# A change to a kernel

A Trainium2 kernel in raw Bass. Each change is traced through the code before it is run; then its result is given, and at the end why.

## The inputs

From the reference program:

~~~python
D_MODEL = 2048
BATCH = 1
SEQ = 256
DEPTH = 2
DEC_BATCH = 8
DEC_SEQ = 1
PAST_LEN = 2048
PAGE_SIZE = 128
HEAD_DIM = 128
BRANCH_W = D_MODEL // 4
N_HEADS = BRANCH_W // HEAD_DIM
N_BRANCH = 5
CONV_W = 4
CONV_DIM = 4 * BRANCH_W
CHUNK = 64
QBLOCK = 64
DSA_TOPK = 256
IDX_HEADS = 8
IDX_DIM = 64
LRU_C = 8.0
ROPE_THETA = 10000.0
N_MEM = 256
LN_EPS = 1e-5
NORM_EPS = 1e-6
DEEPNORM_ALPHA = (2 * DEPTH) ** 0.25
DEEPNORM_BETA = (8 * DEPTH) ** -0.25
IN_SPLITS = (CONV_DIM, BRANCH_W, N_HEADS, N_HEADS,
             BRANCH_W, BRANCH_W, BRANCH_W, BRANCH_W, IDX_HEADS * IDX_DIM, IDX_DIM, IDX_HEADS,
             BRANCH_W, BRANCH_W, BRANCH_W, BRANCH_W,
             BRANCH_W,
             BRANCH_W, BRANCH_W,
             N_BRANCH * D_MODEL)
N_IN = sum(IN_SPLITS)
kernel_name = 'hybrid_gdn_dsa_retnet_rglru_step'
~~~

The reference program's inputs, by name, type and shape:

~~~text
x_prompt: float32 [1, 256, 2048]
x_sample: float32 [8, 1, 2048]
cache_conv: float32 [2, 8, 3, 2048]
cache_dsa_k: float32 [2, 160, 128, 4, 128]
cache_dsa_v: float32 [2, 160, 128, 4, 128]
cache_dsa_idx_k: float32 [2, 160, 128, 64]
cache_mem_k: float32 [2, 8, 256, 4, 128]
cache_mem_v: float32 [2, 8, 256, 4, 128]
state_gdn: float32 [2, 8, 4, 128, 128]
state_ret: float32 [2, 8, 4, 128, 128]
state_lru: float32 [2, 8, 512]
page_table: int32 [8, 16]
mem_prompt: float32 [1, 256, 2048]
w_in: float32 [2, 2048, 19024]
conv_w: float32 [2, 4, 2048]
conv_b: float32 [2, 2048]
gdn_a_log: float32 [2, 4]
gdn_dt_bias: float32 [2, 4]
gdn_norm_w: float32 [2, 128]
lru_lambda: float32 [2, 512]
lru_w_r: float32 [2, 4, 128, 128]
lru_b_r: float32 [2, 512]
lru_w_i: float32 [2, 4, 128, 128]
lru_b_i: float32 [2, 512]
w_mem_kv: float32 [2, 2048, 1024]
w_branch: float32 [2, 5, 512, 2048]
w_out: float32 [2, 2048, 2048]
ln_g: float32 [2, 2048]
ln_b: float32 [2, 2048]
~~~

## The kernel

This version passes the check below. Parts that the changes do not touch are left out, as marked.

~~~python
import math
from contextlib import ExitStack
from itertools import islice
from collections import namedtuple
import numpy as np
import concourse.bass as bass
from concourse import mybir
ALU = mybir.AluOpType
ACT = mybir.ActivationFunctionType
AX = mybir.AxisListType
F32 = mybir.dt.float32
F32R = mybir.dt.float32r
U32 = mybir.dt.uint32
I32 = mybir.dt.int32
P = 128
D = 2048
KC = D // P
# ... lines 18 to 20 left out
DEPTH = 2
NP = 256
NB = 8
T = NP + NB
NMEM = 256
# ... lines 26 to 37 left out
CPS = W // P
SCALE = HD ** -0.5
WSCALE = (IH * ID) ** -0.5
ALPHA = (2 * DEPTH) ** 0.25
# ... lines 42 to 45 left out
GQ, GK, GV, LX, RQ, RK, RV, DQ, DK, DV, DZ, RZ, LZ, IQ, MQ, MZ, GZ = range(17)
COL = {GQ: 0, GK: 512, GV: 1024, LX: 1536, GZ: 2048, DQ: 2568, DK: 3080, DV: 3592, DZ: 4104, IQ: 4616,
       RQ: 5200, RK: 5712, RV: 6224, RZ: 6736, LZ: 7248, MQ: 7760, MZ: 8272}
COL_NARROW, COL_GATE = ((2560, 8), (5128, 72)), 8784
PLACE = {GQ: 0, GK: 1, GV: 2, RQ: 3, DQ: 3, RK: 4, RV: 5, DK: 6, DV: 7, DZ: 8, RZ: 9, LZ: 10, IQ: 11, MQ: 12, GZ: 12,
         MZ: 13, LX: 13}
PLACES = 1 + max(PLACE.values())
HALF = KC // 2
NRING = 4
# ... lines 55 to 61 stand in the diff
        chunks.extend(("in", s, m) for s in slots for m in range(CPS))
    def gates(n, m0=0, m1=KC):
        chunks.extend(("gate", n, m) for m in range(m0, m1))
    chunks.extend(("mem", 0, m) for m in range(2 * CPS))
    project(MQ)
    chunks.extend(("narrow", 0, m) for m in range(2))
# ... lines 68 to 77 left out
LEN = len(plan())
CHUNKS = plan() * DEPTH
RESULTS = [1 + (k == "gate") for k, _, _ in CHUNKS]
FIRST_RESULT = [sum(RESULTS[:i]) for i in range(len(CHUNKS))]
SPLIT = [i for i, (k, _, _) in enumerate(CHUNKS) if k != "mem"]
SPLIT_N = {i: n for n, i in enumerate(SPLIT)}
SPLIT_P = [2 * i + h for i in SPLIT for h in range(2)]
GATES_I = [i for i, (k, _, _) in enumerate(CHUNKS) if k == "gate"]
GATE_N = {i: n for n, i in enumerate(GATES_I)}
def _freed():
    n, out = {"stored": 0, "gate_act": 0, "merged_ok": 0, "out_ok": 0}, []
    for k, _, _ in CHUNKS:
        for s in {"gate": ("gate_act", "merged_ok"), "out": ("out_ok",)}.get(k, ("stored",)):
# ... lines 91 to 113 left out
BEFORE = dict(tables=16, x_T=KC, xh_ok=KC, x_ok=KC)
PER_LAYER = dict(
# ... lines 116 to 118 left out
    vt_mm=8, op_mm=8, mean_mm=1, lru_mm=2, h_mm=1, pidx_mm=2, ln_sum=1, ln_ss=4, params_in=192, tab_in=16,
    ex_ok=4, pT_ok=4, se_ok=2, small_act=2, ik_copied=8, dt_ok=1, conv_act=4, sq=4, rs=4, y_ok=12,
    lru_act=2, lru_a=1, lru_c=1, pidx_rel=2, mh_ok=4, ln_sq=4, ln_rs=1, xh_ok=16, param_cols=1, memT_ok=8,
# ... lines 122 to 125 left out
    h_rows=1, pidx_acc=2, rows_ok=1, ms_ok=4, ln_cen=4, ln_x=16, x_ok=16, rows_out=176, memv_out=16, tail_out=128,
# ... lines 127 to 130 left out
def tables():
# ... lines 132 to 140 left out
    add("ident", eye)
# ... lines 142 to 184 left out
    rows = np.concatenate([e8] * 3 + [np.zeros((8, 8))])
    add("halves", np.concatenate([rows[:, 0:4], rows[:, 4:8]])[0:56])
# ... lines 187 to 211 left out
def trunk(nc, a, o, at, fixed_w):
    n_pool = a.cache_dsa_k.shape[1]
    with ExitStack() as ctx:
        def sb(name, shape, dt=F32):
            return ctx.enter_context(nc.sbuf_tensor(name, shape, dt))
        TMP = 2112
# ... lines 218 to 223 left out
        work = sb("work", [P, TMP + PLACES * CPS * T])
# ... lines 225 to 237 left out
        mb = ctx.enter_context(nc.psum_tensor("mb", [P, 4, 512], F32))
        bb = ctx.enter_context(nc.psum_tensor("bb", [P, 4, 512], F32))
# ... lines 240 to 242 left out
        ident, ones = tb("ident"), tb("ones")
# ... lines 244 to 246 left out
        id8 = ident[0:NB, 0:NB]
        hbase = TMP
        def H(slot):
            b0 = hbase + PLACE[slot] * CPS * T
            return work[:, b0:b0 + CPS * T].rearrange("p (c n) -> p c n", n=T)
        def area(slot, off, n):
            b0 = hbase + PLACE[slot] * CPS * T + off
            return work[:, b0:b0 + n]
        tmpA = work[:, 0:CPS * T].rearrange("p (c n) -> p c n", n=T)
        tmpB = work[:, CPS * T:2 * CPS * T].rearrange("p (c n) -> p c n", n=T)
        tmps = [tmpA, tmpB]
        r1 = area(GV, 0, D)
        r2 = area(MZ, 0, W)
        memrow = area(RK, 0, 2 * D).rearrange("p (t n) -> p t n", t=2)
        memT = area(DZ, 0, KC * NMEM).rearrange("p (c n) -> p c n", n=NMEM)
        xrow = area(GQ, 0, 2 * D).rearrange("p (t n) -> p t n", t=2)
        xsrow = work[0:NB, 0:D]
        pti = merged[:, 0, 0:NB * NPG].bitcast(I32)
        xnew = area(GQ, 0, KC * T).rearrange("p (c n) -> p c n", n=T)
        yrow = area(RK, 0, 2 * D).rearrange("p (t n) -> p t n", t=2)
        ysrow = area(DZ, 0, D)
# ... lines 268 to 274 stand in the diff
        def sm(n, parts=P):
            used[0] += n
            assert used[0] <= 1040
            return small[0:parts, used[0] - n:used[0]]
        abT = sm(T, NB)
        ikw = sm(T, 72)
        cols = sm(2, NB)
# ... lines 282 to 321 left out
        vrow = work[:, 0:2 * W].rearrange("p (t n) -> p t n", t=2)
# ... lines 323 to 334 left out
        bv = work[:, 0:1024].rearrange("p (t n) -> p t n", t=2)
        kzA = work[:, 1024:2048].rearrange("p (t n) -> p t n", t=2)
        rt0, rt1 = heads4(garea(0, 1024)), heads4(garea(1024, 512))
        rv = garea(1536, 1024).rearrange("p (t n) -> p t n", t=2)
        kzC = work[:, 0:1024].rearrange("p (t n) -> p t n", t=2)
# ... lines 340 to 346 left out
        def kq(n):
            return work[:, 512:576].rearrange("p (h b k) -> p h b k", h=NH, b=NB)
        def kq32(h, b):
            c = 512 + 2 * (h * NB + b)
            return work[:, c:c + 32]
        def prod(n):
            return work[:, 576:608]
        def vnew(n):
            return work[:, 608:640].rearrange("p (h b) -> p h b", h=NH)
        khl = work[:, 688:912].rearrange("p (h x) -> p h x", h=NH)
        vhl = work[:, 912:968]
        skrows = work[:, 1056:1312]
        qkb = work[:, 640:672].rearrange("p (h b) -> p h b", h=NH)
        s8 = [work[:, 672 + 8 * i_:680 + 8 * i_] for i_ in range(2)]
# ... lines 361 to 377 left out
        earlier = memkv[:, 9 * WIDE:9 * WIDE + P]
# ... lines 379 to 384 left out
        ids, idsT = work[:, 7 * P:7 * P + NPG], work[0:NPG, 8 * P:9 * P]
        own2 = work[:, 9 * P:11 * P]
        spread = work[0:NPG, 11 * P:13 * P].rearrange("p (t h x) -> p t h x", t=2, x=8)
# ... lines 388 to 397 left out
        names = """tables x_T x_ok pages_ok params_in param_T param_cols mem_T memT_ok half_mm chunk_mm stored
# ... lines 399 to 403 left out
            lg_mm lg_ok ex_ok yc_ok hi_ok lo_ok xh_ok mh_ok ms_ok pr_ok pT_mm pT_ok ov_mm y_e qr_mm qr_ok qb_mm kv_used lt_mm lt_ok lx_ok lp_ok lpt_mm
            lpt_ok sv_mm sy_ok rows_ok rows_out rows_mm rows_copied tab_in gate_act merged_ok out_ok
            ln_sum ln_cen ln_sq ln_ss ln_rs ln_x y_out se_ok mean_ok memv_out tab_id decays_in v_chain a_chain
            cp_out cols_ok yn_ok""".split()
        sem = namedtuple("Semaphores", names)(*[ctx.enter_context(nc.semaphore(n)) for n in names])
# ... lines 409 to 428 left out
        K = [counts(l) for l in range(DEPTH)]
# ... lines 430 to 433 left out
        with nc.Block() as block:
            @block.sync
            def _(sp):
                sp.dma_start(tab[:, 0:P], a.fixed[:, 0:P]).then_inc(sem.tab_id, 16)
                for n in range(4):
                    sp.dma_start(mem_piece(memrow, n), mem_piece(mem_rows, n)).then_inc(mem_in[n], 16)
# ... lines 440 to 443 left out
                for l in range(DEPTH):
                    by_kind, w_branch = weights(l)
                    for i, (kind, x, m) in list(enumerate(CHUNKS))[l * LEN:(l + 1) * LEN]:
                        if kind == "narrow":
                            c0, n = COL_NARROW[m]
                        else:
                            c0 = m * P + (COL[x] if kind == "in" else COL_GATE + BRANCH[x][0] * D if kind == "gate" else 0)
                            n = P
                        w = by_kind.get(kind, by_kind["in"])
                        for h in range(2):
                            p = 2 * i + h
                            if p >= NRING:
                                if CHUNKS[(p - NRING) // 2][0] == "mem":
                                    name, count = spent(p - NRING)
                                    sp.wait_ge(by_name[name], count)
                                else:
                                    sp.wait_ge(sem.lo_ok, lo_count(p - NRING))
                            sp.dma_start(ring[:, p % NRING, :, 0:n], w[:, h * HALF:(h + 1) * HALF, c0:c0 + n])\
                                .then_inc(w_landed[p % NRING], 16)
                        if i == 1:
                            sp.dma_start(tab[:, P:], a.fixed[:, P:]).then_inc(sem.tables, 16)
                        if i == DEPTH * LEN - KC - 4:
                            sp.wait_ge(sem.chunk_mm, products((l + 1) * LEN - 2 * KC - 1) + 1)
                            for dst, src in ((gB, a.ln_g), (bB, a.ln_b)):
                                sp.dma_start(dst, src[l:l + 1, :].rearrange("z d -> (z d)").partition_broadcast(P)).then_inc(sem.tables, 16)
                        if i - 1 in GATE_N:
                            _, n, m = CHUNKS[i - 1]
                            j = GATE_N[i - 1]
                            if j >= 2:
# ... lines 473 to 486 stand in the diff
                def k_steps():
                    for i, (kind, x, m) in enumerate(CHUNKS):
                        l, g = i // LEN, FIRST_RESULT[i]
                        if kind == "mem" and m == 0:
                            pe.wait_ge(sem.memT_ok, K[l].memT_ok + 8)
                        if g >= 4:
# ... lines 493 to 496 left out
                        for q in range(KC):
# ... lines 498 to 512 left out
                            else:
# ... lines 514 to 518 left out
                                if kind == "out" and m == 0 and q % 4 == 0:
                                    pe.wait_ge(sem.ms_ok, K[l].ms_ok + q // 4 + 1)
# ... lines 521 to 542 left out
                def fill(n):
                    for _ in islice(weights, n):
                        pass
                def stream(n=1):
                    planned[0] += n
                    while finished[0] < planned[0]:
                        fill(1)
                def stream_to(i):
                    stream(i - planned[0])
                def bring_memory(l):
                    for t in range(2):
                        for q in range(4):
# ... lines 555 to 557 left out
                            if n >= 4:
                                pe.wait_ge(sem.memT_ok, K[l].memT_ok + n - 3)
                            for c in range(4):
                                mm = pe.transpose(bb[:, n % 4, c * P:(c + 1) * P],
                                                  memrow[:, t, (4 * q + c) * P:(4 * q + c + 1) * P], ident)
                            mm.then_inc(sem.mem_T, 1)
                            if l:
                                fill(4)
# ... lines 566 to 578 stand in the diff
                    base = K[l]
                    def search():
                        pe.matmul(bb[:, 3, 480:481], tb("blk_pages")[0:NB, :], nsc, start=True, stop=True).then_inc(sem.tk_mm, 1)
                        yield
                        for i in range(1 + len(STEPS)):
                            n = STEPS[i - 1][1] if i else 1
# ... lines 585 to 599 left out
                        pe.transpose(bb[:, 1, 0:P], order[:, 0:PAGE], ident).then_inc(sem.tk_mm, 1)
# ... lines 601 to 607 left out
                    for c in range(KC):
                        pe.transpose(bb[:, 0, c * 31:(c + 1) * 31], r1[0:31, c * P:(c + 1) * P], ident[0:31, 0:31])
                    for c in range(CPS):
                        mm = pe.transpose(bb[:, 1, c * 11:(c + 1) * 11], r2[0:11, c * P:(c + 1) * P], ident[0:11, 0:11])
# ... lines 612 to 614 left out
                    def to_rows(src, bank, cols_=(0, P)):
                        c0, c1 = cols_
                        for h in range(NH):
                            mm = pe.transpose(bb[0:c1 - c0, bank, h * P:(h + 1) * P], src[:, h, c0:c1], ident)
                        return mm
                    def attend(n, q, k, v):
                        for t in range(2):
# ... lines 622 to 629 left out
                            for s in range(2):
                                for h in range(NH):
                                    mm = pe.transpose(bb[:, 2 + s, h * P:(h + 1) * P],
                                                      prob(n)[:, h, s * P:(s + 1) * P], ident)
# ... lines 634 to 643 left out
                    def sample_attend(n, qslot):
# ... lines 645 to 659 left out
                        for t in range(2):
                            mm = pe.matmul(bb[0:32, 2, t * P:(t + 1) * P], ls[:, 32 * t:32 * t + 32], ident,
# ... lines 662 to 687 left out
                        pe.transpose(bb[:, 1, 0:P], headrows, ident).then_inc(sem.sv_mm, 1)
# ... lines 689 to 734 left out
                    for j in range(8):
# ... lines 736 to 743 left out
                        for b in range(NB):
                            p0, c0 = 32 * (b % 4), P * (b // 4)
# ... lines 746 to 750 left out
                        for h in range(2):
                            c0 = 16 * j + 8 * h
# ... lines 753 to 756 left out
                    pe.transpose(bb[:, 3, P:2 * P], x1, ident).then_inc(sem.ik_sc, 1)
# ... lines 758 to 763 left out
                    for h in range(NH):
                        b_, c0 = 1 + h // 2, (h % 2) * NP
# ... lines 766 to 802 left out
                    def out_and_state(n, pt0, pt1, v0, v1, kz):
                        for h in range(NH):
                            b_, c0, hs = h // 2, (h % 2) * NP, slice(h * P, (h + 1) * P)
# ... lines 806 to 877 left out
                    def samples_step(n, kslot, qslot, vslot):
# ... lines 879 to 884 left out
                        for h in range(NH):
                            m = NH * n + h
                            pe.wait_ge(stin[h % 2], stin_count(l, m))
                            for b in range(NB):
                                p0, c0 = 32 * (b % 4), P * (b // 4)
# ... lines 890 to 899 left out
                            pe.transpose(bb[0:56, 1, 0:P], vhl, ident).then_inc(sem.vt_mm, 1)
# ... lines 901 to 916 left out
                    for n, s in enumerate((RQ, RK)):
# ... lines 918 to 951 left out
                    for h in range(NH):
                        mm = pe.transpose(bb[0:NB + 1, 0, h * P:(h + 1) * P], H(LX)[:, h, NP - 1:T], ident)
# ... lines 954 to 956 left out
                    for n, s in enumerate((DQ, DK)):
                        rotate(3 + n, s, tb("rot128"))
                        pe.wait_ge(sem.rot_ok, base.rot_ok + 4 + n)
                    for n, s in enumerate((DK, DV)):
# ... lines 961 to 968 left out
                    for t in range(3):
                        m = P if t < 2 else NB
                        mm = pe.transpose(bb[0:m, 0, t * ID:(t + 1) * ID], KI[0:ID, t * P:t * P + m], ident[0:ID, 0:ID])
                    mm.then_inc(sem.rows_mm, 1)
                    fill(10)
# ... lines 974 to 992 left out
                    fill(6)
                    pe.wait_ge(sem.tk_ok, base.tk_ok + COUNTED + 2)
                    pe.transpose(bb[0:NPG, 1, 0:P], ids, ident).then_inc(sem.tk_mm, 1)
                    fill(4)
                    pe.wait_ge(sem.tk_ok, base.tk_ok + COUNTED + 3)
                    for t in range(2):
                        mm = pe.matmul(bb[:, 2, t * P:(t + 1) * P], spread[:, t, :, :].rearrange("p h x -> p (h x)"),
                                       idsT, start=True, stop=True)
                    mm.then_inc(sem.tk_mm, 1)
                    stream(1)
# ... lines 1003 to 1023 stand in the diff
                        pe.wait_ge(sem.out_ok, KC * l + q + 1)
                        mm = pe.matmul(bb[:, 0, 0:T], ones, xnew[:, q, :], start=(q == 0), stop=(q == KC - 1),
                                       skip_group_check=True)
                    mm.then_inc(sem.ln_sum, 1)
                    fill(6)
                    for q in range(4):
                        pe.wait_ge(sem.ln_sq, base.ln_sq + q + 1)
# ... lines 1031 to 1034 left out
                        fill(3)
            @block.scalar
            def _(act):
# ... lines 1038 to 1041 left out
                def split_to(i, h=1):
                    while coming[0] <= min(2 * i + h, 2 * len(CHUNKS) - 1):
# ... lines 1044 to 1052 left out
                        act.activation(hi(wsplit[:, s % 4, 0, :, 0:n]), ring[:, p % NRING, :, 0:n], ACT.Copy)\
# ... lines 1054 to 1057 left out
                def stream(n=1):
                    for i in islice(chunks, n):
                        (kind, x, m), l, g = CHUNKS[i], i // LEN, FIRST_RESULT[i]
                        if kind == "out" and m == 0:
                            act.wait_ge(sem.merged_ok, (l + 1) * len(BRANCH) * KC)
                            for q in range(0, KC, 4):
                                act.activation(hi(xsplit[:, 0, q:q + 4, :]), merged[:, q:q + 4, :], ACT.Copy).then_inc(sem.mh_ok, 1)
# ... lines 1065 to 1069 left out
                        src = mb[:, g % 4, :]
                        if kind == "gate":
                            if GATE_N[i]:
                                act.wait_ge(sem.merged_ok, GATE_N[i])
                            act.activation(gbuf[:, :], src[:, 0:T], ACT.Sigmoid).then_inc(sem.gate_act, 1)
                        elif kind == "mem":
                            if m < CPS:
                                dst, src = mkT[:, m, :], src[:, 0:NMEM]
                            else:
                                dst = mvr[:, :, (m - CPS) * P:(m - CPS + 1) * P]
                                src = src[:, 0:2 * P].rearrange("p (t n) -> p t n", t=2)
                            act.activation(dst, src, ACT.Copy).then_inc(sem.stored, 1)
                        elif kind == "narrow":
                            dst = ikw[0:72, :] if m else abT
                            act.activation(dst, src[0:COL_NARROW[m][1], 0:T], ACT.Copy).then_inc(sem.stored, 1)
                        else:
                            if (x, m) == (DQ, 0):
                                act.wait_ge(sem.yc_ok, K[l].yc_ok + 1)
                            if (x, m) == (DK, 0):
                                act.wait_ge(sem.s_out, K[l].s_out + 16 * NH)
                            act.activation(H(x)[:, m, :], src[:, 0:T],
                                           ACT.Silu if x in (GZ, DZ, RZ, LZ, MZ) else ACT.Copy).then_inc(sem.stored, 1)
                def stream_to(i):
                    stream(i - at_chunk[0])
                def params(l):
                    act.dma_start(r1[0:4, :], at_l(a.conv_w, l)).then_inc(sem.params_in, 16)
                    for i, v in enumerate((a.conv_b, a.ln_g, a.ln_b)):
                        act.dma_start(r1[4 + i:5 + i, :], v[l:l + 1, :]).then_inc(sem.params_in, 16)
                    act.dma_start(r1[7:31, :], at_l(a.cache_conv, l).rearrange("b j n -> (b j) n")).then_inc(sem.params_in, 16)
                    for i, v in enumerate((a.lru_lambda, a.lru_b_r, a.lru_b_i)):
# ... lines 1100 to 1111 left out
                for c in range(KC):
                    act.wait_ge(sem.x_T, c + 1)
                    act.activation(hi(xsplit[:, 0, c, :]), bb[:, c % 4, 0:T], ACT.Copy).then_inc(sem.xh_ok, 1)
                for l in range(DEPTH):
# ... lines 1116 to 1123 left out
                    def attend(n):
                        for t in range(2):
# ... lines 1126 to 1134 left out
                            act.activation(probT(n).rearrange("p s h q -> p (s h q)"),
                                           bb[:, 2:4, :].rearrange("p s x -> p (s x)"), ACT.Copy).then_inc(sem.pT_ok, 1)
# ... lines 1137 to 1161 left out
                    for j in range(8):
                        ahead()
                        act.wait_ge(sem.ik_T, base.ik_T + j + 1)
                        act.activation(ikT, bb[:, 0:2, :].rearrange("p s x -> p (s x)"), ACT.Copy).then_inc(sem.ik_copied, 1)
                        stream(1)
                    def conv_out(i, s):
                        act.wait_ge(sem.conv_done, base.conv_done + i + 1)
                        act.activation(H(s), tmps[i % 2], ACT.Silu if s != LX else ACT.Copy).then_inc(sem.conv_act, 1)
                    def squares(n, src):
                        act.activation(tmpA, src, ACT.Square).then_inc(sem.sq, 1)
                    def roots(n, scale, eps):
                        ahead()
                        act.wait_ge(sem.ss, base.ss + n)
                        mm = act.activation(tmpA, bb[:, :, 0:T], ACT.Sqrt, scale=scale, bias=eps)
# ... lines 1176 to 1184 left out
                    for i, s in enumerate((GQ, GK, GV)):
# ... lines 1186 to 1197 left out
                    for t in range(2):
                        stream(1)
                        for lv in range(6):
                            n = 6 * t + lv
                            act.wait_ge(sem.y_mm, base.y_mm + n + 1)
                            act.activation(ymat.rearrange("p h x -> p (h x)"), bb[:, 3, :], ACT.Copy).then_inc(sem.y_ok, 1)
# ... lines 1204 to 1224 left out
                    for i in range(2):
                        ahead()
                        act.wait_ge(sem.lru_mm, base.lru_mm + i + 1)
                        for h in range(CPS):
                            mm = act.activation(lru(i)[:, h, :], bb[:, h, 0:T], ACT.Sigmoid, bias=qT[:, h, 1 + i:2 + i])
                        mm.then_inc(sem.lru_act, 1)
                        stream(1)
                    for h in range(CPS):
                        act.activation(lru(2)[:, h, :], lru(0)[:, h, :], ACT.Exp, scale=sn4[:, h:h + 1])
                        mm = act.activation(lru(3)[:, h, :], lru(0)[:, h, :], ACT.Tanh, scale=sp4[:, h:h + 1])
# ... lines 1235 to 1252 left out
                    stream(3 + 3)
                    sample_attend(1, KS + 1)
                    out_0 = (l + 1) * LEN - KC
                    stream_to(out_0 + 1)
                    if l + 1 < DEPTH:
                        for n in range(4):
# ... lines 1259 to 1273 stand in the diff
                        act.wait_ge(sem.ln_cen, base.ln_cen + q + 1)
                        if q >= 2:
                            act.wait_ge(sem.ln_ss, base.ln_ss + q - 1)
                        act.activation(tmps[q % 2], xnew[:, 4 * q:4 * q + 4, :], ACT.Square).then_inc(sem.ln_sq, 1)
                    act.wait_ge(sem.ln_ss, base.ln_ss + 4)
                    act.activation(tmpA[:, 0, :], bb[:, 1, 0:T], ACT.Sqrt, scale=1.0 / D, bias=eps[:, 2:3]).then_inc(sem.ln_rs, 1)
                    for q in range(KC):
                        act.wait_ge(sem.ln_x, base.ln_x + q + 1)
                        act.activation(hi(xsplit[:, 0, q, :]), xnew[:, q, :], ACT.Identity, bias=pT[:, q, 6:7]).then_inc(sem.xh_ok, 1)
            @block.vector
            def _(dve):
# ... lines 1285 to 1292 left out
                def split_to(i, h=1):
                    while coming[0] <= min(2 * i + h, 2 * len(CHUNKS) - 1):
# ... lines 1295 to 1300 left out
                        dve.tensor_tensor(hi(wsplit[:, s % 4, 1, :, 0:n]), ring[:, p % NRING, :, 0:n],
                                          wsplit[:, s % 4, 0, :, 0:n], ALU.subtract).then_inc(sem.lo_ok, 1)
# ... lines 1303 to 1305 left out
                def stream(n=1):
                    for i in islice(chunks, n):
                        (kind, x, m), l, g = CHUNKS[i], i // LEN, FIRST_RESULT[i]
                        if kind == "gate" and x == LAST and m < 4:
                            c = slice(4 * m, 4 * m + 4)
                            v(dve.tensor_tensor(xnew[:, c, :], xsplit[:, 0, c, :], xsplit[:, 1, c, :], ALU.add))
                        if kind == "out" and m == 0:
                            for q in range(0, KC, 4):
                                dve.wait_ge(sem.mh_ok, K[l].mh_ok + q // 4 + 1)
                                dve.tensor_tensor(hi(xsplit[:, 1, q:q + 4, :]), merged[:, q:q + 4, :], xsplit[:, 0, q:q + 4, :],
                                                  ALU.subtract).then_inc(sem.ms_ok, 1)
# ... lines 1317 to 1327 left out
                        elif kind == "out":
                            dve.wait_ge(sem.chunk_mm, g + 1)
                            dve.scalar_tensor_tensor(xnew[:, m, :], xnew[:, m, :], ALPHA, mb[:, g % 4, 0:T], ALU.mult, ALU.add)\
                                .then_inc(sem.out_ok, 1)
                def stream_to(i):
                    stream(i - at_chunk[0])
                def bring_memory(l):
                    for t in range(2):
                        for q in range(4):
                            dve.wait_ge(sem.mem_T, K[l].mem_T + 4 * t + q + 1)
# ... lines 1338 to 1343 left out
                for c in range(KC):
                    dve.wait_ge(sem.xh_ok, c + 1)
                    dve.tensor_tensor(hi(xsplit[:, 1, c, :]), bb[:, c % 4, 0:T], xsplit[:, 0, c, :], ALU.subtract).then_inc(sem.x_ok, 1)
                dve.wait_ge(x_in[1], 32)
                v(dve.tensor_copy(ptB[:, :], pti))
                dve.wait_ge(sem.tables, 16)
                v(dve.tensor_copy(hi(pick), tb("eye8x2")[0:2 * NB, :]))
                for l in range(DEPTH):
                    base = K[l]
                    def search():
# ... lines 1354 to 1359 left out
                        v(dve.tensor_reduce(halved, ident.rearrange("p (q k) -> p q k", k=2), AX.X, ALU.add))
# ... lines 1361 to 1472 left out
                    def sample_attend(n):
# ... lines 1474 to 1476 left out
                        dve.tensor_tensor(hi(qhl[:, :, NB:2 * NB]), q, qhl[:, :, 0:NB], ALU.subtract).then_inc(sem.qr_ok, 1)
# ... lines 1478 to 1617 left out
                    dve.tensor_tensor(ktl[:, 1, :], gcb[:, :, NP - 1], gct[:, 1, :], ALU.subtract).then_inc(sem.dt_raw, 1)
# ... lines 1619 to 1683 left out
                    for t in range(2):
# ... lines 1685 to 1694 left out
                        for lv in range(6):
# ... lines 1696 to 1704 left out
                            dve.tensor_tensor(xinvT, xinvT, heads4(bb[:, 0, :]), ALU.subtract).then_inc(sem.z_ok, 1)
# ... lines 1706 to 1708 left out
                        if t == 1:
                            dve.wait_ge(sem.bt_mm, base.bt_mm + 1)
                            v(dve.tensor_tensor(bmat, heads4(bb[:, 3, :]), beta, ALU.mult))
                            dve.tensor_tensor(heads4(bv[:, 1, :]), heads4(bv[:, 1, :]), bmat, ALU.subtract).then_inc(sem.bt_ok, 1)
# ... lines 1713 to 1723 left out
                    def samples_step(n, kslot, qslot, vslot):
# ... lines 1725 to 1738 left out
                        for h in range(NH):
# ... lines 1740 to 1754 left out
                            dve.tensor_tensor(hi(vhl[:, 40:48]), vnew(n)[:, h, :], vhl[:, 0:NB], ALU.subtract).then_inc(sem.vn_ok, 1)
# ... lines 1756 to 1888 left out
                    v(dve.tensor_tensor(page, two_pages[:, :, 1], two_pages[:, :, 0], ALU.subtract))
# ... lines 1890 to 1895 left out
                    v(dve.tensor_copy(spread, ident[0:NPG, 0:NPG].rearrange("p (t x) -> p t x", t=2).unsqueeze(2).to_broadcast([NPG, 2, NPG, 8])))
# ... lines 1897 to 1915 left out
                    dve.tensor_copy(rowsU[:, :, :].rearrange("p t b -> p (t b)"), rowf).then_inc(sem.rows_ok, 1)
                    stream(1)
                    sample_attend(1)
                    out_0 = (l + 1) * LEN - KC
                    stream_to(out_0 + 4)
                    if l + 1 < DEPTH:
# ... lines 1922 to 1953 stand in the diff
                    dve.wait_ge(sem.ln_sum, base.ln_sum + 1)
                    for q in range(4):
                        x4 = xnew[:, 4 * q:4 * q + 4, :]
                        dve.scalar_tensor_tensor(x4, bh(bb[:, 0, 0:T]), -1.0 / D, x4, ALU.mult, ALU.add).then_inc(sem.ln_cen, 1)
                    dve.wait_ge(sem.ln_rs, base.ln_rs + 1)
                    dve.wait_ge(sem.ln_cen, base.ln_cen + 4)
                    v(dve.reciprocal(tmpA[:, 0, :], tmpA[:, 0, :]))
                    for q in range(KC):
                        dve.scalar_tensor_tensor(xnew[:, q, :], xnew[:, q, :], pT[:, q, 5:6], tmpA[:, 0, :], ALU.mult, ALU.mult)\
                            .then_inc(sem.ln_x, 1)
                    for q in range(KC):
                        dve.wait_ge(sem.xh_ok, base.xh_ok + q + 1)
                        dve.scalar_tensor_tensor(hi(xsplit[:, 1, q, :]), xnew[:, q, :], pT[:, q, 6:7], xsplit[:, 0, q, :],
                                                 ALU.add, ALU.subtract).then_inc(sem.x_ok, 1)
            @block.gpsimd
            def _(pool):
                for l in range(DEPTH):
                    base = K[l]
# ... lines 1972 to 1974 left out
                    def put(dst, src, s):
                        pool.dma_start(dst, src).then_inc(s, 16)
                    def kv_loads(n, k_src, v_src):
                        for kind, src in enumerate((k_src, v_src)):
                            for b in range(NB):
# ... lines 1980 to 1990 left out
                                if n == 0:
                                    pool.dma_start(kvb(n, b), src[b].rearrange("(t p) h d -> p t (h d)", p=P))\
                                        .then_inc(kv_in[b % NKV], 16)
                                else:
                                    for t in range(2):
                                        pool.indirect_dma_start(kvb(n, b)[:, t, :], None, src,
# ... lines 1997 to 2014 left out
                    def tail(i, s):
                        pool.wait_ge(sem.tails_ok, base.tails_ok + i + 1)
                        c = slice(s * W, (s + 1) * W)
                        put(at_l(o.p_conv, l).rearrange("b j n -> (b j) n")[:, c], stg[0:3, :], sem.tail_out)
                        put(at_l(o.s_conv, l)[:, 2, c], stg[3:11, :], sem.tail_out)
                    for i, s in enumerate((GQ, GK, GV)):
# ... lines 2021 to 2024 left out
                    def states(n, src, pdst, dst):
                        pool.wait_ge(sem.st_ok, base.st_ok + n + 1)
                        put(at_l(pdst, l).rearrange("b h d e -> d (b h) e"), heads4(stg[:, :]), sem.st_out)
                        s_in, s_to = (at_l(x, l).rearrange("b h d e -> d h b e") for x in (src, dst))
# ... lines 2029 to 2039 left out
                    for i, w in enumerate((a.lru_w_r, a.lru_w_i)):
# ... lines 2041 to 2058 left out
                    pool.wait_ge(sem.rows_ok, base.rows_ok + 1)
                    kv_loads(1, a.cache_dsa_k.rearrange("l g t h d -> (l g t) (h d)"), a.cache_dsa_v.rearrange("l g t h d -> (l g t) (h d)"))
                    pool.wait_ge(sem.rows_out, base.rows_out + 32 + 16 * 9)
                    pool.wait_ge(sem.memv_out, base.memv_out + 16)
                    pool.wait_ge(sem.tail_out, base.tail_out + 128)
                    pool.wait_ge(sem.cp_out, base.cp_out + 16)
# ... lines 2065 to 2070 stand in the diff
        'w_out', 'ln_g', 'ln_b']
_OUTS = [('y_prompt', (1, NP, D)), ('y_sample', (NB, 1, D)),
         ('p_conv', (DEPTH, 1, 3, D)), ('p_gdn', (DEPTH, 1, NH, HD, HD)), ('p_ret', (DEPTH, 1, NH, HD, HD)),
         ('p_lru', (DEPTH, 1, W)), ('p_dsa_k', (DEPTH, 1, NP, NH, HD)), ('p_dsa_v', (DEPTH, 1, NP, NH, HD)),
         ('p_dsa_ik', (DEPTH, 1, NP, ID)), ('p_mem_k', (DEPTH, 1, NMEM, NH, HD)), ('p_mem_v', (DEPTH, 1, NMEM, NH, HD)),
         ('s_conv', (DEPTH, NB, 3, D)), ('s_gdn', (DEPTH, NB, NH, HD, HD)), ('s_ret', (DEPTH, NB, NH, HD, HD)),
         ('s_lru', (DEPTH, NB, W)), ('s_dsa_k', (DEPTH, NB, 1, NH, HD)), ('s_dsa_v', (DEPTH, NB, 1, NH, HD)),
         ('s_dsa_ik', (DEPTH, NB, 1, ID))]
def kernel(**inputs):
# ... lines 2080 to 2085 left out
    fixed, at, levels, decays = tables()
# ... lines 2087 to 2097 left out
~~~

## The check

Each version is built for the chip and then run in the instruction-level simulator with its race detector on. The run must end, and the outputs must be finite and agree with the reference within bounds. A version can fail by a data race, a semaphore race, a deadlock, NaN or inf, wrong values, a read of memory that it has not written, or a refusal by the build. The simulator fills memory that was never written with NaN and refuses most reads of bytes that still belong to an earlier tile.

## Change 1, to the kernel above

~~~diff
--- before.py
+++ after.py
@@ -55,7 +55,8 @@
 NKV = 4
 BRANCH = [(4, MZ), (0, GZ), (2, RZ), (3, LZ), (1, DZ)]
 LAST = len(BRANCH) - 1
-Y_PIECES = ((0, 0, D), (1, 0, 1024), (1, 1024, D), (2, 0, 1024), (2, 1024, 1536), (2, 1536, D))
+Y_PIECES = ((0, 0, 1024), (0, 1024, D), (1, 0, 1024), (1, 1024, 1536), (1, 1536, D))
+Y_GROUPS = ((0, 4), (4, 8), (8, 12), (12, 15), (15, 16))
 def plan():
     chunks = []
     def project(*slots):
@@ -268,7 +269,8 @@
         gB, bB = area(LZ, 0, D), area(GZ, 0, D)
         meanvar = work[:, 0:6].rearrange("p (t k) -> p t k", t=3)
         rstd = work[:, 8:11]
-        stats = work[:, 16:88].rearrange("p (t k) -> p t k", t=3)
+        stats = work[:, 16:106].rearrange("p (t k) -> p t k", t=3)
+        nmr = work[:, 12:15]
         def hi(ap):
             return ap.bitcast(F32R)
         used = [0]
@@ -473,14 +475,14 @@
                                 sp.wait_ge(sem.chunk_mm, products(GATES_I[j - 2]) + 1)
                             sp.dma_start(bring[:, j % 2, :, :], w_branch[:, BRANCH[n][0], :, m * P:(m + 1) * P])\
                                 .then_inc(bw_landed[j % 2], 16)
+                y_rows = o.y_prompt.rearrange("a (t p) n -> p (a t) n", p=P)
                 for i, (n, c0, c1) in enumerate(Y_PIECES):
+                    if i == len(Y_PIECES) - 1:
+                        sp.wait_ge(sem.ln_x, K[DEPTH - 1].ln_x + 2)
+                        sp.dma_start(o.y_sample.rearrange("b t n -> (b t) n"), ysrow[0:NB, :]).then_inc(sem.y_out, 16)
                     sp.wait_ge(sem.yn_ok, 9 + i)
-                    if n == 0:
-                        sp.dma_start(o.y_sample.rearrange("b t n -> (b t) n"), ysrow[0:NB, :]).then_inc(sem.y_out, 16)
-                    else:
-                        sp.dma_start(o.y_prompt.rearrange("a (t p) n -> p (a t) n", p=P)[:, n - 1, c0:c1], yrow[:, n - 1, c0:c1])\
-                            .then_inc(sem.y_out, 16)
-                sp.wait_ge(sem.y_out, 16 * len(Y_PIECES))
+                    sp.dma_start(y_rows[:, n, c0:c1], yrow[:, n, c0:c1]).then_inc(sem.y_out, 16)
+                sp.wait_ge(sem.y_out, 16 * len(Y_PIECES) + 16)
             @block.tensor
             def _(pe):
                 finished, planned = [0], [0]
@@ -566,13 +568,13 @@
                 pe.wait_ge(sem.tab_id, 16)
                 bring_memory(0)
                 for c in range(KC):
+                    fill(4)
                     if c % 8 == 0:
                         pe.wait_ge(x_in[c // 8], 32)
                     pe.wait_ge(*((sem.memT_ok, c + 5) if c < 4 else (sem.x_ok, c - 3)))
                     for t in range(2):
                         pe.transpose(bb[:, c % 4, t * P:(t + 1) * P], xrow[:, t, c * P:(c + 1) * P], ident)
                     pe.transpose(bb[:, c % 4, NP:T], xsrow[:, c * P:(c + 1) * P], id8).then_inc(sem.x_T, 1)
-                    fill(4)
                 pe.wait_ge(sem.x_ok, KC)
                 pe.wait_ge(sem.tables, 16)
                 for l in range(DEPTH):
@@ -1003,21 +1005,23 @@
                     pe.wait_ge(sem.rows_ok, base.rows_ok + 1)
                     sample_attend(1, DQ)
                     out_0 = (l + 1) * LEN - KC
-                    stream_to(out_0 + 4)
                     if l + 1 < DEPTH:
+                        stream_to(out_0 + 4)
                         bring_memory(l + 1)
                         pe.wait_ge(sem.memT_ok, K[l + 1].memT_ok + 8)
                     if l + 1 == DEPTH:
-                        for q in range(KC):
-                            stream_to(min(out_0 + q + 3, out_0 + KC))
-                            pe.wait_ge(sem.out_ok, KC * l + q + 1)
-                            if q and q % 4 == 0:
-                                pe.wait_ge(sem.ln_sq, base.ln_sq + 3 * (q // 4))
-                            for t in range(3):
-                                m = P if t < 2 else NB
-                                mm = pe.transpose(bb[0:m, t, q % 4 * P:(q % 4 + 1) * P], xnew[:, q, t * P:t * P + m], ident)
-                            if q % 4 == 3:
-                                mm.then_inc(sem.ln_sum, 1)
+                        for g, (q0, q1) in enumerate(Y_GROUPS):
+                            for q in range(q0, q1):
+                                stream_to(min(out_0 + q + 1, out_0 + KC))
+                                fill(4)
+                                pe.wait_ge(sem.out_ok, KC * l + q + 1)
+                                if q and q % 4 == 0:
+                                    pe.wait_ge(sem.ln_sq, base.ln_sq + 3 * g)
+                                for t in range(3):
+                                    m = P if t < 2 else NB
+                                    at_ = bb[0:m, t, q % 4 * P:(q % 4 + 1) * P] if q0 % 4 == 0 else bb[0:m, 3, t * P:(t + 1) * P]
+                                    mm = pe.transpose(at_, xnew[:, q, t * P:t * P + m], ident)
+                            mm.then_inc(sem.ln_sum, 1)
                         break
                     for q in range(KC):
                         stream_to(min(out_0 + q + 3, out_0 + KC))
@@ -1259,15 +1263,21 @@
                             act.dma_start(mem_piece(memrow, n), mem_piece(mem_rows, n)).then_inc(mem_in[n], 16)
                     if l + 1 == DEPTH:
                         act.activation(rstd[:, 0:1], eps[:, 2:3], ACT.Sqrt)
-                        for g in range(4):
-                            stream_to(min(out_0 + 4 * g + 6, out_0 + KC))
+                        for g, (q0, q1) in enumerate(Y_GROUPS):
+                            stream_to(min(out_0 + q1 + 1, out_0 + KC))
                             act.wait_ge(sem.ln_sum, base.ln_sum + g + 1)
-                            c = slice(g * 512, (g + 1) * 512)
-                            for t in range(2):
-                                act.activation(yrow[:, t, c], bb[:, t, :], ACT.Copy).then_inc(sem.ln_sq, 1)
-                            act.activation(ysrow[0:NB, c], bb[0:NB, 2, :], ACT.Copy).then_inc(sem.ln_sq, 1)
-                        act.wait_ge(sem.yn_ok, 5)
+                            c = slice(q0 * P, q1 * P)
+                            for t in range(3):
+                                src = bb[:, t, 0:(q1 - q0) * P] if q0 % 4 == 0 else bb[:, 3, t * P:(t + 1) * P]
+                                if t < 2:
+                                    act.activation(yrow[:, t, c], src, ACT.Copy).then_inc(sem.ln_sq, 1)
+                                else:
+                                    act.activation(ysrow[0:NB, c], src[0:NB, :], ACT.Copy).then_inc(sem.ln_sq, 1)
+                        act.wait_ge(sem.yn_ok, 6)
                         act.activation(rstd, meanvar[:, :, 1], ACT.Sqrt, bias=eps[:, 2:3]).then_inc(sem.ln_rs, 1)
+                        act.wait_ge(sem.yn_ok, 8)
+                        act.activation(ysrow[0:NB, :], ysrow[0:NB, :], ACT.Identity, scale=rstd[0:NB, 2:3], bias=nmr[0:NB, 2:3])\
+                            .then_inc(sem.xh_ok, 1)
                         break
                     stream_to(out_0 + KC)
                     for q in range(4):
@@ -1922,32 +1932,30 @@
                         bring_memory(l + 1)
                     if l + 1 == DEPTH:
                         v(dve.memset(meanvar, 0.0))
-                        for g in range(4):
-                            stream_to(min(out_0 + 4 * g + 6, out_0 + KC))
-                            c = slice(g * 512, (g + 1) * 512)
+                        for g, (q0, q1) in enumerate(Y_GROUPS):
+                            stream_to(min(out_0 + q1 + 1, out_0 + KC))
+                            c = slice(q0 * P, q1 * P)
                             for t in range(3):
                                 dve.wait_ge(sem.ln_sq, base.ln_sq + 3 * g + t + 1)
                                 m = P if t < 2 else NB
                                 mm = dve.bn_stats(stats[0:m, t, 6 * g:6 * g + 6], yrow[:, t, c] if t < 2 else ysrow[0:NB, c])
                             mm.then_inc(sem.yn_ok, 1)
-                        dve.wait_ge(sem.yn_ok, 4)
+                        dve.wait_ge(sem.yn_ok, 5)
                         for t in range(3):
                             m = P if t < 2 else NB
                             mm = dve.bn_aggr(meanvar[0:m, t, :], stats[0:m, t, :])
                         mm.then_inc(sem.yn_ok, 1)
-                        dve.wait_ge(sem.yn_ok, 5)
+                        dve.wait_ge(sem.yn_ok, 6)
                         dve.wait_ge(sem.tables, 48)
-                        rows = [ysrow[0:NB, :], yrow[:, 0, :], yrow[:, 1, :]]
-                        for n, (t, m) in enumerate(((2, NB), (0, P), (1, P))):
-                            dve.scalar_tensor_tensor(rows[n], rows[n], meanvar[0:m, t, 0:1], gB[0:m, :], ALU.subtract, ALU.mult)\
-                                .then_inc(sem.yn_ok, 1)
-                            if n == 0:
-                                dve.wait_ge(sem.ln_rs, base.ln_rs + 1)
-                                v(dve.reciprocal(rstd, rstd))
+                        dve.scalar_tensor_tensor(yrow[:, 0, :], yrow[:, 0, :], meanvar[:, 0, 0:1], gB, ALU.subtract, ALU.mult).then_inc(sem.yn_ok, 1)
+                        dve.wait_ge(sem.ln_rs, base.ln_rs + 1)
+                        v(dve.reciprocal(rstd, rstd))
+                        dve.scalar_tensor_tensor(nmr, meanvar[:, :, 0], -1.0, rstd, ALU.mult, ALU.mult).then_inc(sem.yn_ok, 1)
+                        dve.wait_ge(sem.yn_ok, 7)
                         for n, c0, c1 in Y_PIECES:
-                            t, m = ((2, NB), (0, P), (1, P))[n]
-                            dve.wait_ge(sem.yn_ok, 6 + n)
-                            dve.scalar_tensor_tensor(rows[n][:, c0:c1], rows[n][:, c0:c1], rstd[0:m, t:t + 1], bB[0:m, c0:c1],
+                            if n == 1 and c0 == 0:
+                                v(dve.scalar_tensor_tensor(yrow[:, 1, :], yrow[:, 1, :], meanvar[:, 1, 0:1], gB, ALU.subtract, ALU.mult))
+                            dve.scalar_tensor_tensor(yrow[:, n, c0:c1], yrow[:, n, c0:c1], rstd[:, n:n + 1], bB[:, c0:c1],
                                                      ALU.mult, ALU.add).then_inc(sem.yn_ok, 1)
                         break
                     stream_to(out_0 + KC)
@@ -2065,6 +2073,11 @@
                     pool.wait_ge(sem.st_out, base.st_out + 32)
                     pool.wait_ge(sem.s_out, base.s_out + 128)
                     pool.wait_ge(sem.lru_out, base.lru_out + 32)
+                pool.wait_ge(sem.tables, 48)
+                pool.wait_ge(sem.xh_ok, base.xh_ok + 1)
+                pool.tensor_tensor(ysrow[0:NB, :], ysrow[0:NB, :], gB[0:NB, :], ALU.mult).then_inc(sem.ln_x, 1)
+                pool.wait_ge(sem.ln_x, base.ln_x + 1)
+                pool.tensor_tensor(ysrow[0:NB, :], ysrow[0:NB, :], bB[0:NB, :], ALU.add).then_inc(sem.ln_x, 1)
 _INS = ['x_prompt', 'x_sample', 'cache_conv', 'cache_dsa_k', 'cache_dsa_v', 'cache_dsa_idx_k', 'cache_mem_k', 'cache_mem_v',
         'state_gdn', 'state_ret', 'state_lru', 'page_table', 'mem_prompt', 'w_in', 'conv_w', 'conv_b', 'gdn_a_log',
         'gdn_dt_bias', 'gdn_norm_w', 'lru_lambda', 'lru_w_r', 'lru_b_r', 'lru_w_i', 'lru_b_i', 'w_mem_kv', 'w_branch',
~~~

### Trace

1. The hunks, in order.
   - `Y_PIECES` drops the sample row (5 pieces, n in 0..1); `Y_GROUPS` is new.
   - `stats` grows to `work[:, 16:106]`; `nmr` = `work[:, 12:15]` is new.
   - SP: output loop, `y_sample` store after `ln_x`, final `y_out` count.
   - PE: `fill(4)` moves ahead of the x transposes; the last layer's transposes go by five groups, the last in `bb` bank 3, with shorter `stream_to` leads and a new `fill(4)`.
   - ACT: five groups, `yn_ok` 6 and 8, Identity on `ysrow`, `xh_ok`.
   - DVE: five groups, prompt rows only, `nmr`.
   - Pool: two `tensor_tensor` on `ysrow`, `ln_x`.

2. Layout of small buffers. `meanvar` is 0:6, `rstd` 8:11, `nmr` 12:15, `stats` 16:106 = 3 × 30, and 5 groups × 6 = 30. Nothing overlaps, and all lies below TMP = 2112. Every `stats` column is written: group g writes 6g:6g+6 for g = 0..4. `meanvar` is zeroed on 128 partitions first, so the `[:, :, 0]` and `[:, :, 1]` reads of column t=2 on partitions 8..127 are finite, and `rstd` there is sqrt(eps). Closed.

3. Groups cover 4+4+4+3+1 = 16 chunks, widths 512, 512, 512, 384, 128. Are unequal widths handled by `bn_aggr`? Six values per group match a count, a mean and a spread for two interleaved halves, which would weight by count. The Trainium skill does not say; the printed lines show no contradiction. A small risk remains.

4. PSUM addresses. For q=12..14, `q0 % 4 == 0`, so banks 0..2 take columns 0:384; ACT reads `0:(15-12)*P` = 384. For q=15, q0=15 gives bank 3, columns 0:128, 128:256, 256:384; ACT reads the same slices, with `src[0:NB, :]` for the sample. Every byte read is written.

5. Can the bank 3 write meet an older reader? PE at q=15 has waited `out_ok` 16 of the layer, incremented by DVE after its `sample_attend(1)`, and at q=12 waited `ln_sq` base+9, incremented by ACT after its own attention work. Both engines' older reads of bank 3 precede those. While PE writes bank 3, ACT may read banks 0..2 of group 3; these are other banks, so the PSUM collision rule of the Trainium skill's PSUM page is not touched. Bank 0..2 reuse: q=4, 8, 12 wait `3*g` = 3, 6, 9, each group having three ACT increments. Closed.

6. Does the shorter PE lead deadlock? PE at q=3: `stream_to(out_0+4)`, `fill(4)` into chunk 4, waits `out_ok` 4, gives `ln_sum` 1. DVE first runs its kept `stream_to(out_0 + 4)`, giving `out_ok` 1..4, then `stream_to(out_0+5)`, which waits for chunk 4. PE computes chunk 4 at q=4 before waiting for `ln_sq` 3. ACT streams to out_0+5 and then waits `ln_sum` 1, already given. ACT gives `ln_sq` 1..3, DVE does its statistics, PE goes on.

7. Middle: at q=8 PE streams chunk 8 and fills into chunk 9, whose split may be due only in DVE's next `stream_to(out_0+13)`. DVE gets there after `ln_sq` 6, which ACT gives after `ln_sum` 2, given at q=7. DVE's wait for chunk 8 points back to PE's q=8, but PE issues chunk 8 there before it fills into chunk 9. The split-ahead distance is in left-out lines, but PE consumes chunk q1 before any wait on that group's ACT copies. End: `ln_sum` 4 after q=14 needs `out_ok` 15; DVE is then in `stream_to(out_0+16)`, having seen `ln_sq` 9, and waits for chunk 15, which PE computes at q=15 after `ln_sum` 4. `fill` on an exhausted generator does nothing. Closed.

8. The moved `fill(4)` at the start. At c=0 it enters chunk "mem" 0, which waits `memT_ok` 8. All eight groups of memory transposes are issued by `bring_memory(0)`, so their evacuation needs nothing further from PE. Before x_T 16, 64 steps are now issued instead of 60. Could step 61..64 reach chunk 4's `if g >= 4` wait, whose release by ACT (`stored`) comes after ACT's loop over x_T? A chunk runs `for q in range(KC)`, 16 trips; the yield lines are left out. At one yield per trip, 64 steps end inside chunk 3 and stop at its last yield. The earlier code already issued 60 there, so a chunk has at least 15 steps. Mem chunks take no split, so DVE and ACT need not act. Closed to the extent printed.

9. `yn_ok`: five statistics give 1..5, `bn_aggr` 6, the row 0 product 7, `nmr` 8, pieces 9..13. SP waits `9 + i` for i = 0..4, matching. ACT's wait 6 covers `bn_aggr`. DVE waits `ln_rs`, then `v(reciprocal)`, then `nmr`; its wait 7 covers row 0 before the pieces read it. Row 1 goes through `v(...)` at piece (1,0,1024) before being read. No same-engine read is left without its wait, which the Trainium skill's VectorE page requires.

10. `ysrow`: ACT waits `yn_ok` 8, so the statistics reads, `rstd` and `nmr` are done, and its own copies are ordered through `ln_sq`, DVE and back. Identity yields (x−mean)·rstd. `xh_ok` stands at 16+16 = 32 = `base.xh_ok` and becomes 33; Pool waits 33 and `tables` 48 = 16+32. Pool multiplies by `gB`, waits its own `ln_x` 17 (K = 16), adds `bB`, giving 18. SP waits 18. Pool operands are in SBUF, 8 partitions from 0, legal. The value equals the old formula. `base` is still K[1] after Pool's loop.

11. Could another increment meet these `ln_x` or `xh_ok` waits? DVE's 16 `ln_x` and ACT's 16 `xh_ok` of layer 0 precede by far; the last layer breaks before either loop. `y_out` totals 5·16 + 16 = 96, matching the final wait. `y_rows[:, n, c0:c1]` covers both row halves fully.

12. Areas: `yrow` 4224:8320, `ysrow` 8448:10496, `gB` 10560:12608, `bB` 12672:14720 and `xnew` 0:4224 are disjoint.

13. Weighing: the riskiest new access is the bank 3 transpose, closed by `out_ok` 16 and `ln_sq` 9; next are the reordered fills and the unequal statistics groups, where unseen lines decide little. No certain fault was met; a pass is the forecast.

Verdict before the run: it passes the check (chance of passing: 85 in 100).

### Result

The version passed the check. It also gave the right result on a Trainium2 chip.

## Why change 1 passed

A near version failed with a data race:

~~~text
PsumBankConflict: PSUM bank conflict (core 0): PE WRITE(bb) and the earlier Activation READ(bb) both use PSUM bank 4, partitions 0-31, and nothing orders them: the earlier instruction is Activation instruction #1234 and engine PE is only synchronized with Activation instructions through #1233.
Prior Instruction I-26039 : ACT Activation wait:S[ln_sum]>=5 out=[dt.float32@work_set+7872:[[16896, 128], [1, 384]]] in=[dt.float32@bb_set:[[2048, 128], [1, 384]], 0, 1, 0] func=ActivationFunctionType.Copy  update:S[ln_sq]++1
[cut]
~~~

From that version to this one (the hunks that bear on the fault; 2 others are left out):

~~~diff
--- before.py
+++ after.py
@@ -1017,5 +1020,6 @@
                                 for t in range(3):
                                     m = P if t < 2 else NB
-                                    mm = pe.transpose(bb[0:m, t, q % 4 * P:(q % 4 + 1) * P], xnew[:, q, t * P:t * P + m], ident)
+                                    at_ = bb[0:m, t, q % 4 * P:(q % 4 + 1) * P] if q0 % 4 == 0 else bb[0:m, 3, t * P:(t + 1) * P]
+                                    mm = pe.transpose(at_, xnew[:, q, t * P:t * P + m], ident)
                             mm.then_inc(sem.ln_sum, 1)
                         break
@@ -1263,8 +1267,11 @@
                             stream_to(min(out_0 + q1 + 1, out_0 + KC))
                             act.wait_ge(sem.ln_sum, base.ln_sum + g + 1)
-                            c, b = slice(q0 * P, q1 * P), slice(q0 % 4 * P, (q1 - 1) % 4 * P + P)
-                            for t in range(2):
-                                act.activation(yrow[:, t, c], bb[:, t, b], ACT.Copy).then_inc(sem.ln_sq, 1)
-                            act.activation(ysrow[0:NB, c], bb[0:NB, 2, b], ACT.Copy).then_inc(sem.ln_sq, 1)
+                            c = slice(q0 * P, q1 * P)
+                            for t in range(3):
+                                src = bb[:, t, 0:(q1 - q0) * P] if q0 % 4 == 0 else bb[:, 3, t * P:(t + 1) * P]
+                                if t < 2:
+                                    act.activation(yrow[:, t, c], src, ACT.Copy).then_inc(sem.ln_sq, 1)
+                                else:
+                                    act.activation(ysrow[0:NB, c], src[0:NB, :], ACT.Copy).then_inc(sem.ln_sq, 1)
                         act.wait_ge(sem.yn_ok, 6)
                         act.activation(rstd, meanvar[:, :, 1], ACT.Sqrt, bias=eps[:, 2:3]).then_inc(sem.ln_rs, 1)
~~~

The easiest place to break is the transpose for q=15. Group `(15, 16)` gets no `ln_sq` wait, because the guard is `if q and q % 4 == 0`, so PE may transpose while ACT still copies group `(12, 15)` out of `bb` banks 0 to 2. The line that keeps it right is `at_ = ... if q0 % 4 == 0 else bb[0:m, 3, t * P:(t + 1) * P]`. It sends that group to bank 3, and ACT's `src` follows it.

The near version wrote `bb[0:m, t, q % 4 * P:(q % 4 + 1) * P]`, columns 384:512 of banks 0 to 2. Its message names an ACT read 384 columns wide, waiting `ln_sum` >= 5. With base 1, that is 1 + 3 + 1, the first copy of group `(12, 15)`. The PE write has no id, but the q=12 to 14 transposes come before that copy through `ln_sum`, so the only PE write left for that bank is the q=15 transpose for t=0. The columns are disjoint, yet the bank is the same. The PSUM page of the Trainium skill gives the rule: two engines in one bank and quadrant at once collide, whichever bytes they touch. The message applies it too.

Bank 3's older readers are ordered before the write by `out_ok` and the q=12 `ln_sq` wait.

The trace in hindsight. The forecast was right. Step 5 decided it: it places the q=15 write in bank 3 while ACT may still read banks 0 to 2, the pair on which the near version failed.

Step 12 is false: "`yrow` 4224:8320" and its other ranges omit TMP = 2112. Recounted, `xnew` is 2112:6336, `yrow` 6336:10432, `ysrow` 10560:12608, `gB` 12672:14720 and `bB` 14784:16832. The message's 7872 = 6336 + 1536 agrees. They remain disjoint.

Step 8 inferred the steps per chunk, since the yield lines are left out, and step 7 left the split-ahead distance open; the pass and the chip run show no hang in either place. The doubt in step 3 about unequal `bn_stats` groups is settled by the right result on the chip.

To carry over. When a change splits the last group of a PSUM round so that PE can write part of a bank early, check whether another engine may still be reading that bank in the same quadrant; disjoint columns do not help, and a wait, another bank or another quadrant must separate the two.
